# A change to a kernel

A Trainium2 kernel in raw Bass. Each change is traced through the code before it is run; then its result is given, and at the end why.

## The inputs

From the reference program:

~~~python
D_MODEL = 1024
BATCH = 1
SEQ = 1024
DEPTH = 2
DEC_BATCH = 8
DEC_SEQ = 1
PAST_LEN = 256
PAGE_SIZE = 128
N_MIXERS = 2
N_A_LAYERS = (DEPTH + 1) // 2
N_B_LAYERS = DEPTH // 2
WINDOWS = (128, 512, 2048)
DILATIONS = (1, 4, 16)
N_GROUPS = 3
A_HEADS = 8
A_HEAD_DIM = 64
A_BLOCK = 128
R_HEADS = 4
R_QK_DIM = D_MODEL // R_HEADS
R_V_DIM = 2 * R_QK_DIM
R_CHUNK = 128
FFN_HIDDEN = ((8 * D_MODEL + 3 * 256 - 1) // (3 * 256)) * 256
ROPE_THETA = 10000.0
EPS = 1e-6
kernel_name = "dilated_window_retention_hybrid_step"
_drawn_inputs = setup_inputs
def setup_inputs(seed: int = 0) -> dict:
    key = jax.random.key(seed)
    ks = jax.random.split(key, 24)
    f32 = jnp.float32
    def nrm(k, shape, scale):
        return scale * jax.random.normal(k, shape, f32)
    a_width = A_HEADS * A_HEAD_DIM
    r_in = R_HEADS * (2 * R_QK_DIM + 2 * R_V_DIM)
    return {
        "x_prompt": nrm(ks[0], (BATCH, SEQ, D_MODEL), 1.0),
        "x_sample": nrm(ks[1], (DEC_BATCH, DEC_SEQ, D_MODEL), 1.0),
        "cache_kv_g0": nrm(ks[2], (N_A_LAYERS, DEC_BATCH, min(WINDOWS[0], PAST_LEN), 2, A_HEADS, A_HEAD_DIM), 1.0),
        "cache_kv_g1": nrm(ks[3], (N_A_LAYERS, DEC_BATCH, min(WINDOWS[1], PAST_LEN), 2, A_HEADS, A_HEAD_DIM), 1.0),
        "cache_kv_g2": nrm(ks[4], (N_A_LAYERS, DEC_BATCH, min(WINDOWS[2], PAST_LEN), 2, A_HEADS, A_HEAD_DIM), 1.0),
        "state_retention": nrm(ks[5], (N_B_LAYERS, DEC_BATCH, R_HEADS, R_QK_DIM, R_V_DIM), 1.0),
        "mix_norm": 1.0 + nrm(ks[6], (DEPTH, D_MODEL), 0.1),
        "ffn_norm": 1.0 + nrm(ks[7], (DEPTH, D_MODEL), 0.1),
        "a_w_qkv": nrm(ks[8], (N_A_LAYERS, D_MODEL, N_GROUPS * 3 * a_width), D_MODEL ** -0.5),
        "a_q_norm": 1.0 + nrm(ks[9], (N_A_LAYERS, N_GROUPS, A_HEAD_DIM), 0.1),
        "a_k_norm": 1.0 + nrm(ks[10], (N_A_LAYERS, N_GROUPS, A_HEAD_DIM), 0.1),
        "a_w_o": nrm(ks[11], (N_A_LAYERS, a_width, D_MODEL), a_width ** -0.5),
        "r_w_in": nrm(ks[12], (N_B_LAYERS, D_MODEL, r_in), D_MODEL ** -0.5),
        "r_out_norm": 1.0 + nrm(ks[13], (N_B_LAYERS, R_HEADS, R_V_DIM), 0.1),
        "r_w_o": nrm(ks[14], (N_B_LAYERS, R_HEADS * R_V_DIM, D_MODEL), (R_HEADS * R_V_DIM) ** -0.5),
        "f_w_gate": nrm(ks[15], (DEPTH, D_MODEL, FFN_HIDDEN), D_MODEL ** -0.5),
        "f_w_up": nrm(ks[16], (DEPTH, D_MODEL, FFN_HIDDEN), D_MODEL ** -0.5),
        "f_w_down": nrm(ks[17], (DEPTH, FFN_HIDDEN, D_MODEL), FFN_HIDDEN ** -0.5),
    }
def setup_inputs(seed=0):
    import zlib
    import numpy as np
    out = dict(_drawn_inputs(seed))
    spreads = {}
    factors = {'a_q_norm': 2.956}
    for name, (base, spread) in spreads.items():
        noise = np.random.default_rng([zlib.crc32(name.encode()), seed]).standard_normal(out[name].shape)
        drawn = base * np.exp(spread * noise) if base else spread * noise
        out[name] = __import__('jax').numpy.asarray(drawn.astype(out[name].dtype))
    for name, factor in factors.items():
        out[name] = (out[name] * factor).astype(out[name].dtype)
    return out
~~~

## The kernel

This version passes the check below. Parts that the changes do not touch are left out, as marked.

~~~python
from contextlib import ExitStack
import concourse.bass as bass
from concourse import mybir
F32 = mybir.dt.float32
F32R = mybir.dt.float32r
ALU = mybir.AluOpType
ACT = mybir.ActivationFunctionType
AX = mybir.AxisListType
P = 128
D = 1024
KC = D // P
NS, NP = 8, 1024
T = NS + NP
TG = 3
TS = T // TG
MT = 1 + NP // P
UW = 2048
HC = UW // KC
G, H, DH = 3, 8, 64
AW = H * DH
# ... lines 21 to 25 left out
SLOTS = 3
CS = 3
RS = 4
QKV_J, WO_J, FFN_J, R1_J, RO_J = 6 * MT, 8 * TG, 12 + 8 * TG, 12 + 2 * MT + 12, 8 * TG
J_QKV = 0
J_WO = J_QKV + G * QKV_J
J_FFN0 = J_WO + WO_J
J_R1 = J_FFN0 + FG * FFN_J
J_RO = J_R1 + RH * R1_J
J_FFN1 = J_RO + RH * RO_J
U_QKV = 0
U_WO = U_QKV + 6 * G
U_FFN0 = U_WO + 3
U_R1 = U_FFN0 + 3 * FG
U_RO = U_R1 + 6 * RH
U_FFN1 = U_RO + 3 * RH
UNITS = U_FFN1 + 3 * FG
AU = G * NP // P
M_ORDER = (1, 2, 0, 3, 4, 5, 6, 7, 8)
PAIRS = 3 * G
TILES = PAIRS * MT
QB, RW = 3, 3
AT_PIECES = [2 if a // 8 == 2 else 1 for a in range(AU)]
AT_PREV = [1 <= a < 8 or 8 <= a < 16 and a % 2 == 1 for a in range(AU)]
QS = 4
HEAD_ORDER = (2, 4, 3, 5, 0, 6, 1, 7)
TURN_ORDER = (1, 2, 0, 3)
EXP_ORDER = (2, 3, 4, 5, 0, 1, 6, 7)
T_ORDER = (1, 2, 0)
C_ORDER = (2, 3, 4, 5, 6, 7, 0, 1)
OUT_TILES = [(0, 1, 2), (3, 4, 5), (6, 7)]
def free(j, i=0, per=0):
# ... lines 58 to 63 stand in the diff
    return 2 * MT * (n // MT) + 6 * (n % MT // 3) + n % 3 + 4
def tile_stores(n):
    return 4 if M_ORDER[n % MT] == 0 else 1
def stores_to(n, b):
    return sum(tile_stores(x) for x in range(b, n, QB))
def r_stores_to(n, b):
    return sum(4 if x == 6 + M_ORDER.index(0) else 1 for x in range(b, n, RW))
def r_stored(h, n):
    b = n % RW
    return h * (16 * r_stores_to(27, b)) + 16 * (r_stores_to(n, b) + 1)
def tile_columns(m):
    return 0 if m == 0 else NS + P * (m - 1)
def trunk(nc, x, w, c, kv_cache, state_in, y, kv_p, kv_s, ret_p, ret_s, scratch):
    qkv_dram, acc_dram, q_dram, k_dram, v_dram, g_dram = scratch
    ctx = ExitStack()
    def sb(name, shape, dt=F32, scope=None):
        return (scope or ctx).enter_context(nc.sbuf_tensor(name, shape, dt))
    def sem(name):
        return ctx.enter_context(nc.semaphore(name))
    xT = sb("xT", [P, KC, T])
    raw = sb("raw", [P, SLOTS, UW])
    wH = sb("wH", [P, SLOTS, UW], F32R)
    wL = sb("wL", [P, SLOTS, UW], F32R)
    gains = sb("gains", [P, 4, KC])
    small = sb("small", [P, 2])
# ... lines 89 to 91 left out
    ident = sb("ident", [P, P])
    tokn = sb("tokn", [P, 4, MT])
    ron = sb("ron", [P, RH, 4])
    top = ExitStack()
    oH = sb("oH", [P, 4, T], F32R, top)
    oL = sb("oL", [P, 4, T], F32R, top)
    top.close()
    top = ExitStack()
    yH = sb("yH", [P, 4, T], F32R, top)
    yL = sb("yL", [P, 4, T], F32R, top)
    top.close()
    top = ExitStack()
    ropeC = sb("ropeC", [P, MT, DH], scope=top)
    ropeS = sb("ropeS", [P, MT, DH], scope=top)
    qkg = sb("qkg", [P, 2 * G, DH], scope=top)
    junk = sb("junk", [P, AW], scope=top)
# ... lines 108 to 113 left out
    ot = sb("ot", [P, QB, AW], scope=top)
# ... lines 115 to 117 left out
    cosR = sb("cosR", [P, T], scope=top)
    sinR = sb("sinR", [P, T], scope=top)
    B = ExitStack()
    hidH = sb("hidH", [P, 2, T], F32R, B)
    hidL = sb("hidL", [P, 2, T], F32R, B)
    B.close()
    B = ExitStack()
    rw = sb("rw", [P, RW, 2 * TS], scope=B)
    un = sb("un", [P, 4, TS], scope=B)
    xs2 = sb("xs2", [P, KC, NS], scope=B)
    B.close()
    top.close()
    top = ExitStack()
    sb("top", [P, 2 * T], scope=top)
    sb("top_hidden", [P, 4 * T], scope=top)
    gt = sb("gt", [P, 3, TS], scope=top)
    ur = sb("ur", [P, 3, TS], scope=top)
    A = ExitStack()
    hH = sb("hH", [P, KC, T], F32R, A)
    hL = sb("hL", [P, KC, T], F32R, A)
    B = ExitStack()
    xs0 = sb("xs0", [P, KC, NS], scope=B)
    B.close()
    sq = sb("sq", [P, 4, TS], scope=A)
    acc = sb("acc", [P, T], scope=A)
    rt = sb("rt", [P, TG, TS], scope=A)
    A.close()
    A = ExitStack()
    bS = sb("bS", [P, 2, NS, H], scope=A)
    bl = sb("bl", [NS * H, 4], scope=A)
    B = ExitStack()
# ... lines 149 to 162 stand in the diff
    cw = sb("cw", [P, 2, G, H], scope=B2)
    cm = sb("cm", [P, 4, H], scope=B2)
    cp = sb("cp", [P, AW], scope=B2)
    bV = sb("bV", [P, NS, 2, AW], scope=B2)
    B2.close()
    B.close()
    B = ExitStack()
    bP = sb("bP", [NS * H, 2 * P], scope=B)
    bM = sb("bM", [P, NS, NS * H], scope=B)
    bT = sb("bT", [P, 2, NS, NS * H], scope=B)
    bD = sb("bD", [P, AW // 2], scope=B)
    bE = sb("bE", [P, 2, NS], scope=B)
    bA = sb("bA", [P, AW // 2], scope=B)
    B.close()
    A.close()
    A = ExitStack()
    kd = sb("kd", [P, 2, 2, P], scope=A)
    qd = sb("qd", [P, 2, 2, P], scope=A)
    sT = sb("sT", [P, 2, P], scope=A)
    state = sb("state", [P, 2, RV], scope=A)
    rsq = sb("rsq", [P, 4, P], scope=A)
    rr = sb("rr", [P, 2, P], scope=A)
    ry = sb("ry", [P, 2, 4, P], scope=A)
    zS = sb("zS", [P, RS, 2, RV], scope=A)
    zV = sb("zV", [P, RS, RV], scope=A)
# ... lines 188 to 209 left out
    ps = ctx.enter_context(nc.psum_tensor("ps", [P, 8, 512], F32))
# ... lines 211 to 218 left out
    table_loaded = sem("table_loaded")
# ... lines 220 to 225 left out
    stored = [sem(f"stored{b}") for b in range(QB)]
# ... lines 227 to 232 left out
    aqk_loaded = [sem(f"aqk_loaded{b}") for b in range(QS)]
    av_loaded = [sem(f"av_loaded{b}") for b in range(QS)]
# ... lines 235 to 275 left out
    def tok(t):
        return slice(t * TS, (t + 1) * TS)
# ... lines 278 to 281 left out
    with nc.Block() as block:
        @block.gpsimd
        def _(pool):
            for s in range(SLOTS):
                if s == 2:
                    pool.wait_ge(x_loaded[TG - 1], 16)
                if s == 0:
                    pool.dma_start(raw[:, 0, 0:2 * AW], w[0, :, 0:2 * AW]).then_inc(w_first, 16)
                    pool.dma_start(raw[:, 0, 2 * AW:UW], w[0, :, 2 * AW:UW]).then_inc(raw_loaded[0], 16)
# ... lines 291 to 308 left out
            for u in range(3, U_WO + SLOTS):
                pp, part = (u - SLOTS) // 2, (u - SLOTS) % 2
                pool.wait_ge(lo_ready[u % SLOTS], u // SLOTS)
                pool.wait_ge(job_done, 2 * MT * pp + tile_done(M_ORDER.index(0)) - 3 * (1 - part))
# ... lines 313 to 340 left out
                load(h, 0, first)
                load(h, 1, first)
                for ch in range(8):
                    pool.wait_ge(rsq_ready, h * 8 + (ch + 1))
                    pool.tensor_tensor(rsq[:, 0:2, :], rsq[:, 0:2, :], rsq[:, 2:4, :], ALU.add).then_inc(rsq_half, 1)
                    pool.wait_ge(rsq_half, h * 8 + (ch + 1))
                    pool.tensor_tensor(rsq[:, 0, :], rsq[:, 0, :], rsq[:, 1, :], ALU.add).then_inc(rsq_added, 1)
                load(h, 2, first)
            square_sums(3)
            with pool.Fori(first + RH, UNITS // SLOTS) as r:
                for s in range(SLOTS):
                    load(r, s)
        @block.sync
        def _(sp):
            sp.dma_start(gains[:, :, :], c["gains"]).then_inc(x_loaded[0], 16)
            sp.dma_start(xT[:, 0:4, tok(0)], x[:, 0:4, tok(0)]).then_inc(x_loaded[0], 16)
            sp.dma_start(xT[:, 4:KC, tok(0)], x[:, 4:KC, tok(0)]).then_inc(x_second, 16)
            sp.dma_start(xT[:, :, tok(1)], x[:, :, tok(1)]).then_inc(x_loaded[1], 16)
            for dst, src in ((small[:, :], c["small"]), (ident[:, :], c["ident"]),
                             (ropeC[:, :, :], c["ropeC"]), (ropeS[:, :, :], c["ropeS"]), (qkg[:, :, :], c["qkg"])):
                sp.dma_start(dst, src).then_inc(const_loaded, 16)
            sp.dma_start(xT[:, :, tok(2)], x[:, :, tok(2)]).then_inc(x_loaded[2], 16)
            for r, m in enumerate(M_ORDER):
                if r >= 3:
                    sp.wait_ge(row_sum, r - 2)
# ... lines 366 to 374 stand in the diff
                else:
                    sp.wait_ge(drained[n % NB], n // NB + 2)
                dst = qkv_dram[pp // 3, pp % 3, :, :]
                if m == 0:
                    for j in range(4):
                        sp.dma_start(dst[0:NS, j * P:(j + 1) * P], ot[32 * j:32 * j + NS, b, 0:P]).then_inc(stored[b], 16)
                else:
# ... lines 382 to 401 stand in the diff
                        (slice(0, 64), 1, kv_cache[1][b, :, cols].rearrange("(l r) n -> l r n", r=4)[:, 0, :]),
                        (slice(64, 80), 1, kv_cache[2][b, :, cols].rearrange("(l r) n -> l r n", r=16)[:, 0, :]),
                        (slice(80, 83), 1, qkv_dram[:, 1 + s, b, :]))
            def sample_load(b):
                if b >= 2:
                    sp.wait_ge(b_scored, b - 1)
                for part, tl, src in cache_rows(b, 0):
                    sp.dma_start(bK[part, b % 2, tl, :], src).then_inc(b_loaded[b % 2], 16)
                for part, tl, g in ((slice(0, P), 0, 0), (slice(0, 64), 1, 1), (slice(64, 80), 1, 2)):
# ... lines 411 to 419 stand in the diff
                sp.wait_ge(stored[b], 16 * (stores_to(TILES, b) + 1))
            sample_load(0)
            sample_load(1)
            for a in range(AU):
                sp.wait_ge(acc_ready, a + 1)
                for part, dst in pieces(acc_dram[a // 8], a):
                    sp.dma_start(dst, al[part, a % 2, :, :].rearrange("p h n -> p (h n)")).then_inc(acc_stored[a % 2], 16)
                if 1 <= a and a + QS - 1 < AU:
                    at_load(a + QS - 1, (2,), av_loaded)
                if a + QS < AU:
                    at_load(a + QS, (0, 1), aqk_loaded)
                if 2 <= a + 1 < NS:
                    sample_load(a + 1)
                if a == NS + 2:
                    sp.wait_ge(b_scored, NS)
                    sp.dma_start(bM[:, :, :], c["blockmask"]).then_inc(table_loaded, 16)
                    sp.dma_start(bD[:, :], c["diagmask"]).then_inc(table_loaded, 16)
                    sp.dma_start(bE[:, :, :], c["select"]).then_inc(table_loaded, 16)
            for k in range(2):
                sp.wait_ge(acc_stored[k], 16 + 16 * sum(AT_PIECES[k::2]))
            def cb_load(m):
                rows = slice(C_ORDER[m] * P, (C_ORDER[m] + 1) * P)
                sp.dma_start(cb[:, m % CS, :, :, :].rearrange("p g h n -> p g (h n)"),
                             acc_dram[:, rows, :].rearrange("g p n -> p g n")).then_inc(cb_loaded[m % CS], 16)
            def bv_load(b):
                for part, tl, src in cache_rows(b, 1):
                    sp.dma_start(bV[part, b, tl, :], src).then_inc(bv_loaded[b // 2], 16)
# ... lines 447 to 456 left out
            for g in range(G):
                sp.dma_start(kv_s[g][:, 0:kv_s[g].shape[1] - 1, :], kv_cache[g][:, 1:, :]).then_inc(copied, 16)
            for g in range(G):
                n = kv_p[g].shape[0]
                for s in range(2):
                    sp.dma_start(kv_p[g][:, s, :], qkv_dram[g, 1 + s, T - n:T, :]).then_inc(copied, 16)
                    sp.dma_start(kv_s[g][:, kv_s[g].shape[1] - 1, s * AW:(s + 1) * AW], qkv_dram[g, 1 + s, 0:NS, :]).then_inc(copied, 16)
            sp.wait_ge(job_done, J_FFN0)
            sp.dma_start(cosR[:, :], c["cosR"]).then_inc(table_loaded, 16)
            sp.dma_start(sinR[:, :], c["sinR"]).then_inc(table_loaded, 16)
            sp.dma_start(ron[:, :, :], c["ron"]).then_inc(table_loaded, 16)
            def r1_stores(h):
# ... lines 469 to 476 left out
                for v, m in enumerate(M_ORDER):
                    sp.wait_ge(v_ready, h * MT + (v + 1))
# ... lines 479 to 496 left out
            def chunk_load(h, ch):
                k, c_ = ch % RS, chunk_slot(ch)
                head = bass.ds(h, 1)
                cols = slice(NS + ch * P, NS + (ch + 1) * P)
# ... lines 501 to 527 left out
            def chunk_loads(h, first=False):
# ... lines 529 to 531 left out
                if first:
                    sp.dma_start(eye[:, :, :, :], c["eye"]).then_inc(table_loaded, 16)
                    sp.dma_start(gsel[:, :], c["gsel"]).then_inc(table_loaded, 16)
# ... lines 535 to 573 left out
            sp.wait_ge(copied, 16 * (G + 4 * G + TG - 1 + KC))
# ... lines 575 to 578 left out
        def _(act):
# ... lines 580 to 605 left out
            for k in range(KC):
# ... lines 607 to 612 left out
                if k < 4:
                    hi = act.activation(wH[:, 0, k * AW:(k + 1) * AW], raw[:, 0, k * AW:(k + 1) * AW], ACT.Copy)
# ... lines 615 to 624 left out
            for n in range(TILES):
                pp, m, b = n // MT, M_ORDER[n % MT], n % NB
                if n % MT == 0:
                    cut_hi(2 * pp + 2, 2 * MT * pp)
                if n % MT == 6:
                    cut_hi(2 * pp + 3, 2 * MT * pp + 15)
                if n < MT and n + 3 < MT:
# ... lines 632 to 634 left out
                if pp % 3 < 2:
# ... lines 636 to 643 left out
                    if n < MT:
# ... lines 645 to 650 left out
                else:
                    if n == 2 * MT:
                        act.wait_ge(tok_ready, 1)
                    act.wait_ge(stored[n % QB], 16 * (stores_to(n, n % QB) + 1))
                    act.activation(ot[:, n % QB, 0:heads * DH], ps[:, b, 0:heads * DH], ACT.Copy, scale=tokn[:, 2, m:m + 1]).then_inc(drained[b], 1)
                if n == MT - 1:
                    act.activation(tokn[:, 3, :], tokn[:, 0, :], ACT.Sqrt, scale=1.0 / EPS).then_inc(tok_root, 1)
            for b in range(QB):
                act.wait_ge(stored[b], 16 * (stores_to(TILES, b) + 1))
            for b in range(NB):
                act.sem_inc(drained[b], G * QKV_J // NB - len(range(b, TILES, NB)))
            def queries(f):
                act.wait_ge(q_turned, f + 1)
                if f:
                    act.wait_ge(s_done, 2 * f)
                act.activation(aq[:, :, :], ps[:, 0, :].rearrange("p (c t) -> p c t", c=4), ACT.Copy).then_inc(aq_ready, 1)
            def exps(f, xs):
                for x in xs:
                    w_ = sc[:, f % 2, x, (0 if AT_PREV[f] else P):2 * P]
                    act.activation(w_, w_, ACT.Exp, bias=al[:, f % 2, x, DH:DH + 1],
                                   accum_out=al[:, f % 2, x, DH + 1:DH + 2]).then_inc(p_ready, 1)
            def turned_odd(a, n):
                q = TURN_ORDER[n]
                act.wait_ge(p_turned, 4 * a + n + 1)
                src = ps[:, 7, :].rearrange("p (x h t) -> p x h t", x=2, h=2)
                if AT_PREV[a]:
# ... lines 677 to 683 stand in the diff
            queries(0)
            queries(1)
            exps_half(0, 0)
            exps_half(0, 1)
            for a in range(AU):
                turned_odd(a, 1)
                turned_odd(a, 3)
                if a + 2 < AU:
                    queries(a + 2)
                if a + 1 < AU:
                    exps_half(a + 1, 0)
                    exps_half(a + 1, 1)
            act.wait_ge(b_step, 2)
            act.activation(bP[:, 0:211], bP[:, 0:211], ACT.Exp, bias=bl[:, 0:1], accum_out=bl[:, 1:2]).then_inc(b_exp, 1)
            cut_hi(U_WO + 2, J_WO)
            def tile_exp(m):
                act.wait_ge(c_max, 3 * m + 3)
                act.activation(cw[:, m % 2, :, :], cw[:, m % 2, :, :], ACT.Exp).then_inc(cw_exp, 1)
            tile_exp(0)
            for m in range(NP // P):
                act.wait_ge(c_step, 4 * m + 4)
                for hh in range(H):
                    part = cb[:, m % CS, 2, hh, 0:DH]
                    mult = act.activation(part, part, ACT.Copy, scale=cw[:, m % 2, 2, hh:hh + 1])
                mult.then_inc(cw_exp, 1)
                if m + 1 < NP // P:
                    tile_exp(m + 1)
                if m:
                    act.wait_ge(co_turned, m)
                    cols = slice(NS + C_ORDER[m - 1] * P, NS + (C_ORDER[m - 1] + 1) * P)
                    act.activation(oH[:, :, cols], ps[:, 6, :].rearrange("p (c t) -> p c t", c=4), ACT.Copy).then_inc(o_hi, 1)
            act.wait_ge(co_turned, NP // P)
            cols = slice(NS + C_ORDER[-1] * P, NS + (C_ORDER[-1] + 1) * P)
# ... lines 717 to 746 left out
            def r1_head(h, first):
                def unit_cut(u):
                    cut_hi(U_R1 + u + 2, J_R1 + (0, 6, 12, 12 + 15, 12 + 2 * MT, 18 + 2 * MT)[u], h, 6, R1_J)
# ... lines 750 to 754 left out
                if first:
                    act.wait_ge(ms_done, 1)
                    act.activation(tokn[:, 3, :], ps[:, 6, 0:2 * MT].rearrange("p (m a) -> p m a", a=2)[:, :, 0], ACT.Sqrt, bias=epsb,
# ... lines 758 to 771 left out
                for u in range(2):
                    unit_cut(4 + u)
                    for q in range(6):
                        jj = 12 + 2 * MT + u * 6 + q
                        act.wait_ge(drained[jj % NB], drain(J_R1 + jj, h, R1_J))
                        act.activation(rw[:, n % RW, 0:TS], rw[:, n % RW, 0:TS], ACT.Silu).then_inc(silu_done, 1)
                        if first and u == 0 and q == 0:
                            act.wait_ge(table_loaded, 16 * 8)
# ... lines 780 to 844 left out
        def _(pe):
# ... lines 846 to 850 left out
            def token_sums():
                for m in range(MT):
                    c0 = tile_columns(m)
                    for p0, p1 in [(0, P)] if m else [(32 * j, 32 * j + 32) for j in range(4)]:
                        mm = pe.matmul(ps[p0:p1, 6, 2 * m:2 * m + 2], acc[:, c0:c0 + p1 - p0], ones[:, 0:2], start=True, stop=True)
                mm.then_inc(ms_done, 1)
# ... lines 857 to 859 left out
            def passes(out, lhs, rhs, base=None):
                n = len(lhs)
                for k in range(n):
                    if base is not None:
                        pe.wait_ge(h_lo, base + k + 1)
                    for q, (a, b) in enumerate(((0, 0), (0, 1), (1, 0))):
                        mm = pe.matmul(out, lhs[k][a], rhs[k][b], start=(k == 0 and q == 0), stop=(k == n - 1 and q == 2))
                return mm
# ... lines 868 to 870 left out
            def tile_part(s, part, m, b, xs, base=None):
                c0 = tile_columns(m)
                if m == 0:
                    for kc in range(part * 4, part * 4 + 4):
                        for j in range(4):
                            mm = pe.matmul(ps[32 * j:32 * j + NS, b, 0:P], xs[:, kc, :], raw[:, s, kc % 4 * AW + j * P:kc % 4 * AW + (j + 1) * P],
                                           start=(kc == 0), stop=(kc == KC - 1))
                    return mm
                for kc in range(part * 4, part * 4 + 4):
                    if base is not None:
                        pe.wait_ge(h_lo, base + kc + 1)
                    if base == 0 and part:
                        pe.wait_ge(dve_first, kc - 2)
                    for q, (x_, w_) in enumerate(((hH, wH), (hH, wL), (hL, wH))):
                        mm = pe.matmul(ps[:, b, :], x_[:, kc, c0:c0 + P], w_[:, s, kc % 4 * AW:(kc % 4 + 1) * AW],
                                       start=(kc == 0 and q == 0), stop=(kc == KC - 1 and q == 2))
                return mm
# ... lines 888 to 901 left out
                            passes(ps[:, b, 0:TS], wv, [[x_[:, k, tok(t)] for x_ in (oh, ol)] for k in range(4)])\
                                .then_inc(job_done, 1)
                            j += 1
                            if n and j - j0 == 2 * KC + 4:
                                sums(n, 0)
                if n:
                    sums(n, 1)
            pe.wait_ge(dve_first, 1)
            for _ in range(24):
                pe.matmul(ps[:, 7, 0:P], ones[:, :], ones[:, :], start=True, stop=True)
            for pp in range(PAIRS):
                for a in range(3):
                    for part in range(2):
                        if a == 0 and pp:
                            unit_ready(2 * pp + part)
                        for n in range(MT * pp + 3 * a, MT * pp + 3 * a + 3):
                            m, b = M_ORDER[n % MT], n % NB
                            if part == 0:
                                if pp == 0 and n > 3:
                                    pe.wait_ge(h_lo, ((tile_columns(m) + P - 1) // TS + 1) * KC)
                                pe.wait_ge(drained[b], n // NB + 1)
                            tile_part((2 * pp + part) % SLOTS, part, m, b, xs0, {0: 0, 3: KC}.get(n)).then_inc(job_done, 1)
            def turn(f):
                k = f % QS
                pe.wait_ge(aqk_loaded[k], 32 * sum(AT_PIECES[k:f + 1:QS]))
# ... lines 927 to 938 stand in the diff
                pe.wait_ge(ak_ready, f + 1)
                if f:
                    pe.wait_ge(s_masked, 4 * f)
                for n, x in enumerate(HEAD_ORDER):
                    rows = slice(x // 4 * DH, (x // 4 + 1) * DH)
                    if n == 4 and f >= 2:
                        pe.wait_ge(acc_ready, f - 1)
                    for hf in ((0, 1) if AT_PREV[f] else (1,)):
                        mm = pe.matmul(ps[:, 2 + x // 2, (x % 2) * 256 + hf * P:(x % 2) * 256 + (hf + 1) * P],
                                       aq[rows, x % 4, :], ak[rows, (f + 1 + hf) % 2, x % 4, :], start=True, stop=True)
                    if n in (3, 7):
                        mm.then_inc(s_done, 1)
            def turn_p(a, n):
                q = TURN_ORDER[n]
                pe.wait_ge(p_ready, 8 * a + 2 * n + 2)
                if a or n >= 2:
                    pe.wait_ge((pt_ready, pt_ready2)[n % 2], 2 * a + n // 2)
                for x in (2 * q, 2 * q + 1):
                    for hf in ((0, 1) if AT_PREV[a] else (1,)):
                        mm = pe.transpose(ps[:, 6 + n % 2, (x % 2) * 256 + hf * P:(x % 2) * 256 + (hf + 1) * P],
                                          sc[:, a % 2, x, hf * P:(hf + 1) * P], ident[:, :])
                mm.then_inc(p_turned, 1)
            def values(a):
                k = a % QS
                halves = (0, 1) if AT_PREV[a] else (1,)
                pe.wait_ge(av_loaded[k], 16 * sum(AT_PIECES[k:a + 1:QS]))
                if a + 1 < AU:
                    pe.wait_ge(s_masked, 4 * (a + 1) + 3)
                for n, q in enumerate(TURN_ORDER):
                    pe.wait_ge((pt_ready, pt_ready2)[n % 2], 2 * a + n // 2 + 1)
                    for x in (2 * q, 2 * q + 1):
# ... lines 970 to 976 stand in the diff
                pe.wait_ge(drained[b], drain(J_WO - NB + b))
            turn(0)
            scores(0)
            turn(1)
            for a in range(AU):
                if a + 1 < AU:
                    scores(a + 1)
                for n in range(4):
                    turn_p(a, n)
                if a + 2 < AU:
                    turn(a + 2)
                values(a)
            pe.wait_ge(b_scored, NS)
            pe.wait_ge(acc_ready, AU)
            pe.transpose(ps[0:64, 3, 0:P], bS[:, 0, :, :].rearrange("p b h -> p (b h)"), ident[:, :])
            pe.transpose(ps[0:64, 3, P:P + 83], bS[0:83, 1, :, :].rearrange("p b h -> p (b h)"), ident[0:83, 0:83]).then_inc(b_turned, 1)
            pe.wait_ge(b_step, 4)
            pe.transpose(ps[:, 4, 0:64], bP[:, 0:P], ident[0:64, 0:64])
            pe.transpose(ps[0:83, 4, 64:128], bP[:, P:P + 83], ident[0:64, 0:64]).then_inc(b_pturned, 1)
            def combined(m):
                pe.wait_ge(co_ready, m + 1)
                if m:
                    pe.wait_ge(o_lo, m)
                for p in range(4):
                    mm = pe.transpose(ps[:, 6, p * P:(p + 1) * P], cp[:, p * P:(p + 1) * P], ident[:, :])
                mm.then_inc(co_turned, 1)
# ... lines 1003 to 1005 left out
                for rows, tl in ((slice(0, P), 0), (slice(0, 83), 1)):
                    for half in range(2):
                        mm = pe.matmul(ps[64 * half:64 * half + 64, 7, 0:AW // 2], bT[rows, tl, m, :], bV[rows, m, tl, half * (AW // 2):(half + 1) * (AW // 2)],
                                       start=(m == 0 and tl == 0), stop=(m == NS - 1 and tl == 1))
                if m == NS - 1:
                    mm.then_inc(b_pv, 1)
            def mixed(n):
# ... lines 1013 to 1018 left out
                if n == 14:
                    pe.wait_ge(b_diag, 1)
                    for p in range(4):
                        mm = pe.matmul(ps[:, 7, p * NS:(p + 1) * NS], bA[:, p % 2 * P:(p % 2 + 1) * P], bE[:, p // 2, :], start=True, stop=True)
                    mm.then_inc(b_out, 1)
# ... lines 1024 to 1058 left out
            def r1_head(h, first):
                jj = 0
                for u in (0, 1, 2, 4, 5):
                    s = unit_ready(U_R1 + u, h, 6)
                    if u == 2:
                        for a in range(3):
                            for part in range(2):
                                if a == 0 and part == 1:
                                    unit_ready(U_R1 + 3, h, 6)
                                for v in range(3 * a, 3 * a + 3):
                                    if part == 0 and v < NB:
                                        bank_free(J_R1 + 12 + v, h, R1_J)
                                    if part == 0 and v >= NB:
                                        pe.wait_ge(v_ready, h * MT + (v - NB + 1))
                                    tile_part((U_R1 + 2 + part) % SLOTS, part, M_ORDER[v], v % NB, xs2).then_inc(job_done, 1)
                        jj += 2 * MT
                    else:
                        if u == 4:
                            pe.wait_ge(v_ready, h * MT + (MT - 2))
                        for x, t in enumerate(T_ORDER):
                            for f in range(2):
# ... lines 1080 to 1084 left out
                                if u == 4 and x == 0:
                                    pe.wait_ge(v_ready, h * MT + (MT - 1 + f))
# ... lines 1087 to 1092 left out
            def ro_head(h, last):
                for q in range(NB):
                    pe.wait_ge(drained[q], free(J_RO + q, h, RO_J))
                def keys(ch):
# ... lines 1097 to 1100 left out
                    for f in range(2):
                        mm = pe.transpose(ps[:, 0, f * P:(f + 1) * P], rkT[:, c_, f, :], ident[:, :])
                    mm.then_inc(k_up, 1)
                    pe.wait_ge(sT_ready, h * 8 + (ch + 1))
                    for f in range(2):
                        mm = pe.matmul(ps[:, 1, 0:P], rkT[:, c_, f, :], rqT[:, c_, f, :], start=(f == 0), stop=(f == 1))
                    mm.then_inc(rs_done, 1)
# ... lines 1108 to 1112 left out
                def samples(b):
# ... lines 1114 to 1117 left out
                    for f in range(2):
                        for j in range(4):
                            mm = pe.matmul(ps[32 * j:32 * j + 32, 7, 0:P], zm[:, f, b, :], zS[:, b % RS, f, j * P:(j + 1) * P],
                                           start=(b == 0 and f == 0), stop=(b == NS - 1 and f == 1))
                    mm.then_inc(z_read, 1)
                keys(0)
                for ch in range(8):
# ... lines 1125 to 1136 left out
                    for f in range(2):
                        mm = pe.matmul(ps[:, 2 + f, :], kd[:, k, f, :], rv[:, chunk_slot(ch), :], start=(ch == 0), stop=True, skip_group_check=True)
                    mm.then_inc(up_done, 1)
                    pe.wait_ge(sT_ready, h * 8 + (ch + 2))
                    for e in range(4):
                        mm = pe.matmul(ps[:, 4 + k, e * P:(e + 1) * P], rv[:, chunk_slot(ch), e * P:(e + 1) * P], sT[:, k, :],
                                       start=(ch == 0), stop=True, skip_group_check=True)
                    mm.then_inc(ro_done, 1)
# ... lines 1145 to 1149 left out
                def before(n):
# ... lines 1151 to 1154 left out
                    if n == 2:
                        pe.wait_ge(st_ready, h * 16 + 16)
                        pe.wait_ge(zl_step, h * 2 + 1)
                        pe.wait_ge(table_loaded, 16 * 10)
# ... lines 1159 to 1161 left out
                    if n == 5:
# ... lines 1163 to 1165 left out
                        pe.transpose(ps[:, 6, 0:P], zo[:, :], ident[:, :]).then_inc(zo_turned, 1)
# ... lines 1167 to 1176 left out
        def _(dve):
# ... lines 1178 to 1195 left out
            for b in range(QB):
                dve.sem_inc(stored[b], 16)
# ... lines 1198 to 1204 left out
            def samples_scaled(part):
                k4 = slice(part * 4, part * 4 + 4)
                tt(xs0[:, k4, :], xT[:, k4, 0:NS], gains[:, 0, k4].rearrange("p (k a) -> p k a", a=1).broadcast_to([P, 4, NS]), ALU.mult)
            def block_low(u, k):
                cols = slice(k * AW, (k + 1) * AW)
# ... lines 1210 to 1236 left out
            for n in range(TILES):
                pp, m, b = n // MT, M_ORDER[n % MT], n % NB
                if n % MT == 0:
                    cut_lo(2 * pp + 2)
                if n % MT == 6:
                    cut_lo(2 * pp + 3)
                if n < MT:
# ... lines 1244 to 1247 left out
                if n == MT:
# ... lines 1249 to 1251 left out
                    continue
                k, heads = qk_tiles % 2, 2 if m == 0 else H
                dve.wait_ge(root_q, qk_tiles + 1)
                dve.reciprocal(ri[:, k, 0:heads], rq[:, k, 0:heads]).then_inc(rope_step, 1)
                dve.wait_ge(rope_step, steps + 1)
                for h in range(heads):
                    stt(out=qn[:, h, :], in0=ps[:, b, h * DH:(h + 1) * DH], scalar=ri[:, k, h:h + 1],
                        in1=qkg[:, pp // 3 * 2 + pp % 3, :], op0=ALU.mult, op1=ALU.mult)\
                        .then_inc(drained[b] if h == heads - 1 else rope_step, 1)
                steps += heads
                dve.wait_ge(rope_step, steps)
                dve.wait_ge(drained[b], n // NB + 2)
                tt(qc[:, 0:heads, :], qn[:, 0:heads, :], ropeC[:, m:m + 1, :].broadcast_to([P, heads, DH]), ALU.mult).then_inc(rope_step, 1)
                for a in range(2):
                    tt(qs[:, 0:heads, a * 32:(a + 1) * 32], qn[:, 0:heads, (1 - a) * 32:(2 - a) * 32],
                       ropeS[:, m:m + 1, a * 32:(a + 1) * 32].broadcast_to([P, heads, 32]), ALU.mult).then_inc(rope_step, 1)
                steps += 3
                dve.wait_ge(rope_step, steps)
                dve.wait_ge(stored[n % QB], 16 * (stores_to(n, n % QB) + 1))
                tt(ot[:, n % QB, 0:heads * DH].rearrange("p (h d) -> p h d", h=heads), qc[:, 0:heads, :], qs[:, 0:heads, :], ALU.add)\
                    .then_inc(rope_done, 1)
                qk_tiles += 1
            def keys(f):
                dve.wait_ge(k_turned, f + 1)
                dve.tensor_copy(ak[:, f % 2, :, :], ps[:, 1, :].rearrange("p (c t) -> p c t", c=4)).then_inc(ak_ready, 1)
# ... lines 1277 to 1282 stand in the diff
                       mask.rearrange("p (x w) -> p x w", x=1).broadcast_to([P, 2, 2 * P - w0]), ALU.add).then_inc(s_masked, 1)
            def maxima(f, half):
                k, w0 = f % 2, 0 if AT_PREV[f] else P
                if half == 0:
                    dve.wait_ge(acc_stored[k], 16 + 16 * sum(AT_PIECES[k:f:2]))
                dve.wait_ge(s_masked, 4 * f + 2 * half + 2)
                for q in TURN_ORDER[2 * half:2 * half + 2]:
                    x = slice(2 * q, 2 * q + 2)
                    mx = dve.tensor_reduce(al[:, k, x, DH:DH + 1], sc[:, k, x, w0:2 * P], AX.X, ALU.max, negate=True)
                mx.then_inc(m_ready, 1)
            def turned_even(a, n):
                q = TURN_ORDER[n]
                dve.wait_ge(p_turned, 4 * a + n + 1)
                src = ps[:, 6, :].rearrange("p (x h t) -> p x h t", x=2, h=2)
                if AT_PREV[a]:
                    dve.tensor_copy(pt[:, 2 * q:2 * q + 2, :, :], src).then_inc(pt_ready, 1)
                else:
                    dve.tensor_copy(pt[:, 2 * q:2 * q + 2, 1, :], src[:, :, 1, :]).then_inc(pt_ready, 1)
            def sample_scores(b):
                for tl, n, done in ((0, P, b_red), (1, 83, b_scored)):
# ... lines 1303 to 1309 stand in the diff
                maxima(0, half)
            keys(1)
            for a in range(AU):
                if a + 1 < AU:
                    masked(a + 1, 0)
                turned_even(a, 0)
                if a + 1 < AU:
                    masked(a + 1, 1)
                turned_even(a, 2)
                if a + 2 < AU:
                    keys(a + 2)
                if a + 1 < AU:
                    maxima(a + 1, 0)
                    maxima(a + 1, 1)
                dve.wait_ge(pv_done, a + 1)
                dve.tensor_copy(al[:, a % 2, :, 0:DH], ps[:, 2, :].rearrange("p (x d) -> p x d", x=H)).then_inc(acc_ready, 1)
                if 1 <= a <= NS:
                    sample_scores(a - 1)
            def low_o(m):
                dve.wait_ge(o_hi, m + 1)
                cols = slice(NS + C_ORDER[m] * P, NS + (C_ORDER[m] + 1) * P)
                tt(oL[:, :, cols], ps[:, 6, :].rearrange("p (c t) -> p c t", c=4), oH[:, :, cols], ALU.subtract).then_inc(o_lo, 1)
            def weights(m):
                c_, k = m % CS, m % 2
                dve.wait_ge(cb_loaded[c_], 16 * (m // CS + 1))
                tt(cm[:, 0, :], cb[:, c_, 0, :, DH], cb[:, c_, 1, :, DH], ALU.min).then_inc(c_max, 1)
# ... lines 1336 to 1338 left out
                tt(cw[:, k, :, :], cm[:, 1:2, :].broadcast_to([P, G, H]), cb[:, c_, :, :, DH], ALU.subtract).then_inc(c_max, 1)
            def normed_weights(m):
# ... lines 1341 to 1348 left out
                tt(cw[:, k, :, :], cw[:, k, :, :], cm[:, 3:4, :].broadcast_to([P, G, H]), ALU.mult).then_inc(c_step, 1)
# ... lines 1350 to 1359 left out
            dve.wait_ge(table_loaded, 16 * 5)
# ... lines 1361 to 1410 left out
            tt(bA[:, :], ps[:, 7, 0:AW // 2], bD[:, :], ALU.mult).then_inc(b_diag, 1)
# ... lines 1412 to 1462 left out
            def r1_head(h, first):
                n = 0
                for u, scale in ((0, 1.0), (1, RQ ** -0.5)):
                    cut_lo(U_R1 + u + 2, h, 6)
                    for x, t in enumerate(T_ORDER):
# ... lines 1468 to 1472 left out
                        if first and u == 0:
                            recip(2, x)
                            dve.wait_ge(table_loaded, 16 * 8)
# ... lines 1476 to 1501 left out
                for u in range(2, 6):
# ... lines 1503 to 1505 left out
                    for q in range(6):
                        jj = 12 + 2 * MT + (u - 4) * 6 + q
                        n = 6 + MT + (u - 4) * 6 + q
# ... lines 1509 to 1514 left out
            def ro_head(h, last):
# ... lines 1516 to 1526 left out
                def y_low(ch):
                    dve.wait_ge(y_hi, h * 8 + (ch + 1))
                    cols = slice(NS + ch * P, NS + (ch + 1) * P)
# ... lines 1530 to 1539 left out
                for ch in range(8):
# ... lines 1541 to 1545 left out
                    if ch == 0:
                        dve.wait_ge(zqg_loaded, h * 48 + 48)
                        dve.wait_ge(table_loaded, 16 * 10)
                        for f in range(2):
                            for r in range(4):
                                mm = tt(zm[:, f, :, r * NS:(r + 1) * NS], zq[:, 0, f, :].rearrange("p (a b) -> p b a", a=1).broadcast_to([P, NS, NS]),
                                        eye[:, :, r, :], ALU.mult)
                            mm.then_inc(zm_ready, 1)
# ... lines 1554 to 1593 left out
def weight_units(a_w_qkv, a_w_o, r_w_in, r_w_o, f_w_gate, f_w_up, f_w_down):
# ... lines 1595 to 1613 left out
    def wide(w, c0):
        for half in range(2):
            put(w[half * 4 * P:(half + 1) * 4 * P, c0:c0 + AW].reshape(4, P, AW).transpose(1, 0, 2))
    for c0 in range(0, 3 * G * AW, AW):
# ... lines 1618 to 1631 left out
def tables():
    import numpy as np
    f = np.float32
    def angles(pos, half):
        inv = (10000.0 ** (-np.arange(half, dtype=f) / f(half)).astype(np.float64)).astype(f)
# ... lines 1637 to 1641 left out
    cols = np.stack([np.arange(P) % 32] + [tile_columns(m) + np.arange(P) for m in range(1, MT)], 1)
# ... lines 1643 to 1645 left out
    out["cosR"], out["sinR"] = cos.T, sin.T
    i = np.arange(P)
    ok_self = i[None, :] <= i[:, None]
    out["maskP"] = np.where(np.concatenate([i[None, :] >= i[:, None], ok_self], 1), 0.0, -1e38)
    out["maskD"] = np.where(ok_self & (i[None, :] // 64 == i[:, None] // 64), 0.0, -1e38)
    out["ident"] = np.eye(P)
# ... lines 1652 to 1666 left out
    diagonal = h[:, None] == np.arange(AW)[None, :] // DH
    out["diagmask"] = np.concatenate([diagonal[:, :AW // 2], diagonal[:, AW // 2:]], 0)
# ... lines 1669 to 1671 left out
def kernel(x_prompt, x_sample, cache_kv_g0, cache_kv_g1, cache_kv_g2, state_retention,
# ... lines 1673 to 1689 left out
    x_in = given("x", x.T.reshape(KC, P, T).transpose(1, 0, 2))
# ... lines 1691 to 1695 left out
    qk = np.stack([np.asarray(a_q_norm)[0], np.asarray(a_k_norm)[0]], 1).reshape(2 * G, DH)
    c["qkg"] = given("qkg", np.broadcast_to(qk[None], (P, 2 * G, DH)))
    c["ron"] = given("ron", np.asarray(r_out_norm)[0].reshape(RH, 4, P).transpose(2, 0, 1))
    caches = [np.asarray(a)[0] for a in (cache_kv_g0, cache_kv_g1, cache_kv_g2)]
    kv_cache = [given(f"cache{g}", a.reshape(NS, -1, 2 * AW)) for g, a in enumerate(caches)]
    state_in = given("state_in", np.asarray(state_retention)[0])
    y = result("y", (P, KC, T))
    keep = (128, 512, 1024)
    kv_p = [result(f"kv_p{g}", (keep[g], 2, AW)) for g in range(G)]
    kv_s = [result(f"kv_s{g}", (NS, a.shape[1], 2 * AW)) for g, a in enumerate(caches)]
    ret_p = result("ret_p", (RH, RQ, RV))
    ret_s = result("ret_s", (NS, RH, RQ, RV))
    scratch = (kept("qkv_rows", (G, 3, T, AW)), kept("acc_rows", (G, NP, H * (DH + 2))), kept("q_cols", (RH, P, 2, T)),
               kept("k_cols", (RH, P, 2, T)), kept("v_rows", (RH, T, RV)), kept("g_cols", (RH, P, 4, T)))
    trunk(nc, x_in, w, c, kv_cache, state_in, y, kv_p, kv_s, ret_p, ret_s, scratch)
    r = run_bass_kernel_spmd(nc, [arrays], core_ids=[0]).results[0]
    rows = r["y"].transpose(1, 0, 2).reshape(D, T).T
    out = [rows[NS:][None], rows[:NS][:, None]]
    for g in range(G):
# ... lines 1715 to 1719 left out
~~~

## The check

Each version is built for the chip and then run in the instruction-level simulator with its race detector on. The run must end, and the outputs must be finite and agree with the reference within bounds. A version can fail by a data race, a semaphore race, a deadlock, NaN or inf, wrong values, a read of memory that it has not written, or a refusal by the build. The simulator fills memory that was never written with NaN and refuses most reads of bytes that still belong to an earlier tile.

## Change 1, to the kernel above

~~~diff
--- before.py
+++ after.py
@@ -58,6 +58,8 @@
     return i * (per // NB) + (j // NB + 1)
 def drain(j, i=0, per=0):
     return i * (per // NB) + (j // NB + 2)
+def unit_slot(a):
+    return QS - 1 - a % QS
 def chunk_slot(ch):
     return (ch + RS - 1) % RS
 def tile_done(n):
@@ -149,14 +151,15 @@
     bK = sb("bK", [P, 2, 2, AW], scope=B)
     bQ = sb("bQ", [P, 2, 2, AW], scope=B)
     B2 = ExitStack()
-    maskP = sb("maskP", [P, 2 * P], scope=B2)
     maskD = sb("maskD", [P, P], scope=B2)
-    qkv = sb("qkv", [P, QS, 3, AW], scope=B2)
     aq = sb("aq", [P, 4, P], scope=B2)
     ak = sb("ak", [P, 2, 4, P], scope=B2)
     sc = sb("sc", [P, 2, H, 2 * P], scope=B2)
     pt = sb("pt", [P, H, 2, P], scope=B2)
     al = sb("al", [P, 2, H, DH + 2], scope=B2)
+    sb("pad_attention", [P, 460], scope=B2)
+    qkv = sb("qkv", [P, QS, 3, AW], scope=B2)
+    maskP = sb("maskP", [P, 2 * P], scope=B2)
     B2.close()
     B2 = ExitStack()
     cb = sb("cb", [P, CS, G, H, DH + 2], scope=B2)
@@ -366,9 +369,28 @@
                 for part in ([slice(32 * j, 32 * j + 32) for j in range(4)] if m == 0 else [slice(0, P)]):
                     rows = slice(0, 32) if m == 0 else slice(tile_columns(m), tile_columns(m) + P)
                     sp.dma_start(xr[part, r % 3, :], c["x_rows"][rows, :]).then_inc(xr_loaded[r % 3], 16)
+            def pieces(src, a):
+                g, i = a // 8, a % 8
+                if g == 0:
+                    return [(slice(0, P), src[i * P:(i + 1) * P, :])]
+                if g == 1:
+                    return [(slice(0, P), src.rearrange("(l r) n -> r l n", r=4)[i // 2, i % 2 * P:(i % 2 + 1) * P, :])]
+                by_residue = src.rearrange("(l r) n -> r l n", r=16)
+                return [(slice(q * 64, (q + 1) * 64), by_residue[2 * i + q, :, :]) for q in range(2)]
+            def at_load(a, tensors, loaded):
+                for s in tensors:
+                    for part, src in pieces(qkv_dram[a // 8, s, NS:T, :], a):
+                        sp.dma_start(qkv[part, unit_slot(a), s, :], src).then_inc(loaded[a % QS], 16)
             qk_tiles = 0
             for n in range(TILES):
                 pp, m, b = n // MT, M_ORDER[n % MT], n % QB
+                if n == TILES - MT:
+                    for q in range(QB):
+                        sp.wait_ge(stored[q], 16 * (stores_to((G - 1) * 3 * MT, q) + 1))
+                    for a in range(2):
+                        at_load(a, (0, 1), aqk_loaded)
+                        at_load(a, (2,), av_loaded)
+                    sp.dma_start(maskP[:, :], c["maskP"]).then_inc(table_loaded, 16)
                 if pp % 3 < 2:
                     qk_tiles += 1
                     sp.wait_ge(rope_done, qk_tiles)
@@ -382,20 +404,7 @@
                     sp.dma_start(dst[tile_columns(m):tile_columns(m) + P, :], ot[:, b, :]).then_inc(stored[b], 16)
             sp.wait_ge(job_done, J_WO)
             sp.wait_ge(rope_done, G * 2 * MT)
-            sp.dma_start(maskP[:, :], c["maskP"]).then_inc(table_loaded, 16)
             sp.dma_start(maskD[:, :], c["maskD"]).then_inc(table_loaded, 16)
-            def pieces(src, a):
-                g, i = a // 8, a % 8
-                if g == 0:
-                    return [(slice(0, P), src[i * P:(i + 1) * P, :])]
-                if g == 1:
-                    return [(slice(0, P), src.rearrange("(l r) n -> r l n", r=4)[i // 2, i % 2 * P:(i % 2 + 1) * P, :])]
-                by_residue = src.rearrange("(l r) n -> r l n", r=16)
-                return [(slice(q * 64, (q + 1) * 64), by_residue[2 * i + q, :, :]) for q in range(2)]
-            def at_load(a, tensors, loaded):
-                for s in tensors:
-                    for part, src in pieces(qkv_dram[a // 8, s, NS:T, :], a):
-                        sp.dma_start(qkv[part, a % QS, s, :], src).then_inc(loaded[a % QS], 16)
             def cache_rows(b, s):
                 cols = slice(s * AW, (s + 1) * AW)
                 return ((slice(0, P), 0, kv_cache[0][b, :, cols]),
@@ -411,9 +420,7 @@
                     n = part.stop - part.start
                     sp.dma_start(bQ[part, b % 2, tl, :], qkv_dram[g, 0, b, :].partition_broadcast(n)).then_inc(b_loaded[b % 2], 16)
                 sp.dma_start(bQ[80:83, b % 2, 1, :], qkv_dram[:, 0, b, :]).then_inc(b_loaded[b % 2], 16)
-            for b in range(QB):
-                sp.wait_ge(stored[b], 16 * (stores_to((G - 1) * 3 * MT, b) + 1))
-            for a in range(QS):
+            for a in range(2, QS):
                 at_load(a, (0, 1), aqk_loaded)
                 at_load(a, (2,), av_loaded)
             for b in range(QB):
@@ -677,7 +684,7 @@
                     act.activation(pt[:, 2 * q:2 * q + 2, :, :], src, ACT.Copy).then_inc(pt_ready2, 1)
                 else:
                     act.activation(pt[:, 2 * q:2 * q + 2, 1, :], src[:, :, 1, :], ACT.Copy).then_inc(pt_ready2, 1)
-            act.wait_ge(table_loaded, 32)
+            act.wait_ge(table_loaded, 16)
             def exps_half(a, half):
                 act.wait_ge(m_ready, 2 * a + half + 1)
                 exps(a, EXP_ORDER[4 * half:4 * half + 4])
@@ -927,12 +934,12 @@
                 if f:
                     pe.wait_ge(ak_ready, f)
                 for p in range(4):
-                    mm = pe.transpose(ps[:, 1, p * P:(p + 1) * P], qkv[:, k, 1, p * P:(p + 1) * P], ident[:, :])
+                    mm = pe.transpose(ps[:, 1, p * P:(p + 1) * P], qkv[:, unit_slot(f), 1, p * P:(p + 1) * P], ident[:, :])
                 mm.then_inc(k_turned, 1)
                 if f:
                     pe.wait_ge(aq_ready, f)
                 for p in range(4):
-                    mm = pe.transpose(ps[:, 0, p * P:(p + 1) * P], qkv[:, k, 0, p * P:(p + 1) * P], ident[:, :])
+                    mm = pe.transpose(ps[:, 0, p * P:(p + 1) * P], qkv[:, unit_slot(f), 0, p * P:(p + 1) * P], ident[:, :])
                 mm.then_inc(q_turned, 1)
             def scores(f):
                 pe.wait_ge(aq_ready, f + 1)
@@ -970,7 +977,7 @@
                         hd = 2 * (x % 4) + x // 4
                         for hf in halves:
                             mm = pe.matmul(ps[:, 2, x * DH:(x + 1) * DH], pt[:, x, hf, :],
-                                           qkv[:, (k - 1 + hf) % QS, 2, hd * DH:(hd + 1) * DH],
+                                           qkv[:, unit_slot(a - 1 + hf), 2, hd * DH:(hd + 1) * DH],
                                            start=(hf == halves[0]), stop=(hf == 1))
                 mm.then_inc(pv_done, 1)
             for b in range(NB):
@@ -1277,6 +1284,8 @@
             def masked(f, half):
                 w0 = 0 if AT_PREV[f] else P
                 mask = maskD[:, :] if f >= 16 else maskP[:, w0:2 * P]
+                if f == 16 and half == 0:
+                    dve.wait_ge(table_loaded, 32)
                 dve.wait_ge(s_done, 2 * f + half + 1)
                 for q in TURN_ORDER[2 * half:2 * half + 2]:
                     tt(sc[:, f % 2, 2 * q:2 * q + 2, w0:2 * P], ps[:, 2 + q, :].rearrange("p (x w) -> p x w", x=2)[:, :, w0:2 * P],
@@ -1303,7 +1312,7 @@
                     dve.wait_ge(b_prod, 2 * b + tl + 1)
                     dve.tensor_reduce(bS[0:n, tl, b, :], bK[0:n, b % 2, tl, :].rearrange("p (h d) -> p h d", h=H), AX.X, ALU.add)\
                         .then_inc(done, 1)
-            dve.wait_ge(table_loaded, 32)
+            dve.wait_ge(table_loaded, 16)
             keys(0)
             for half in range(2):
                 masked(0, half)
~~~

### Trace

1. The hunks in order.
   - `unit_slot(a)` returns 3 - a%4 and replaces `a % QS` as the slot of `qkv`.
   - Scope B2: `maskP` and `qkv` move to the end, behind a 460-float pad.
   - `pieces` and `at_load` move up. At n == TILES - MT the sync queue waits on `stored`, loads units 0 and 1, and loads `maskP` (+16 on `table_loaded`).
   - `maskP` leaves the place after `job_done >= J_WO`. `maskD` stays there.
   - The `stored` waits for the groups move with it, and the later loop becomes `range(2, QS)`.
   - ScalarE: `table_loaded` 32 becomes 16.
   - TensorE: `turn` and `values` index by `unit_slot`.
   - VectorE: a wait of 32 at f == 16, and the opening wait goes from 32 to 16.

2. Placement, in bytes from the base of scope A. `hH` is 0 to 33024 and `hL` 33024 to 66048. `xs0` is 66048 to 66304. `sq`, `acc`, `rt` end at 71552, 75680, 79808. In the new B2, `bS` ends at 512, `bl` 528, `bK` 8736, `bQ` 16928, `maskD` 17440, `aq` 19488, `ak` 23584, `sc` 39968, `pt` 48160, `al` 52384 and the pad 54224. `qkv` ends at 78816 and `maskP` at 79840, 32 bytes past the old end of the scope. With this packing the peak grows by only 32 bytes.

3. Do the early loads hit live projection operands? Unit 0 goes to slot 3, 72672 to 78816. Unit 1 goes to slot 2, 66528 to 72672. `maskP` follows. All lie above `hL` and 224 bytes past `xs0`. Beneath are `sq`, `acc` and `rt`, the work space of the normalisation. Before n = 72 the sync queue has waited for `rope_done` of tile 71, which comes after that tile's matmuls and all earlier VectorE tiles. Some users of `sq` and `rt` stand in left-out lines. The printed ones belong before the first tiles or to later phases.

4. Slots 1 and 0 cover 54240 to 66528, so they overlap `hL` and `xs0`. Units 2 and 3 use them after `sp.wait_ge(job_done, J_WO)`, with J_WO = 3*54 = 162, every projection half-tile. That wait closes the overlap.

5. Slot arithmetic. Units 0, 1, 2, 3, 4 take slots 3, 2, 1, 0, 3. For a = 1, `values` reads slots 3 and 2, which hold units 0 and 1. For a = 23 it reads only slot 0, since `AT_PREV[23]` is False. For a = 0 only hf = 1 is used, giving slot 3. Unit a+3's values replace those of a-1 after `acc_ready >= a+1`, which follows `pv_done` of a. The renaming is a bijection, consistent in load and read.

6. DRAM sources. Units 0 and 1 read group 0, stored by tiles 0 to 26. The wait covers `stores_to(54, q)`, tiles 0 to 53. Can partial increments of a later store meet it? Each new writer of `ot[:, b]` first waits `stored[b] >= 16 * (stores_to(n, b) + 1)`, so one tile's stores per buffer are in flight, and by tile 72 tiles up to 68 have landed. The threshold is sound.

7. The ScalarE wait falls from 32 to 16. The old value also implied that the projections had ended, because both mask loads came after `job_done`. `queries(0)` writes `aq` inside `hH`. It first waits `q_turned >= 1`, raised by transposes behind all projection matmuls on TensorE, and matmuls complete in program order per the Trainium skill's TensorE page. `ak` waits on `k_turned` likewise, `sc` on `s_done`, and `al` on `s_masked`. Banks 0 and 1 are guarded by the loop over `drained[b]` before `turn(0)`. These overlays stay ordered.

8. Later tenants of B2. `cb` begins at 16928 and now lies over `maskD`, `aq`, `ak` and part of `sc`. `cb_load` and `bv_load` are defined after both `acc_stored` waits, which cover all 24 units. `acc_ready` 24 follows the last `pv_done`, so every attention read is over.

9. `table_loaded`. Increments: `maskP` +16 at n = 72; `maskD` +16 after `job_done` and `rope_done`. Waits: ScalarE and VectorE at 16 before the first unit, VectorE at 32 before f = 16. Question: can `maskD` help to meet the wait for 16? Between the two issues the sync queue waits for `drained`, `job_done` and `rope_done`. None is raised by anything that waited for `maskP`, since the waits for 16 come after VectorE's and ScalarE's projection work. Nothing holds `maskD` back until `maskP` has landed.

10. By hand: `maskP` may have given 15 of its 16 increments, its last engine still writing, when `maskD` is issued. One early increment of `maskD` makes 16. VectorE passes `dve.wait_ge(table_loaded, 16)` and `masked(0, 0)` may read unfinished rows of `maskP`. The Trainium skill's DMA page describes this: engines finish independently, and two DMAs in flight on one semaphore let a wait pass before the first has landed. It also says completion is not FIFO per issuing engine. The nine tiles between the issues make it unlikely in time, but give no order.

11. Do other users of this semaphore have the same form? The wait for 16 * 5 covers the masks and the three tables. Those tables are issued after `b_scored >= NS`. VectorE raises that by the end of unit 8, before the new f == 16 wait. So `blockmask`, `diagmask` and `select` may now be issued before anyone waited for 32. Their increments can then meet the 32 wait too, with `maskD` unfinished. In the old code the first wait for 32 preceded `b_scored`. The trigger a == NS + 2 = 10 confirms that the tables are issued around unit 10, well before f = 16.

12. Weighing. Slots, byte ranges, DRAM order and overlays hold. The faults are on `table_loaded`: the wait for 16 can be met by `maskP` or `maskD`, and the wait for 32 by `maskD` or the three tables. The missing order exists on every schedule, and a detector that follows order should meet the wait for 16 first. A data race on `maskP` would be only its consequence. The forecast is a semaphore race.

Verdict before the run: it fails with a semaphore race (chance of passing: 7 in 100).

### Result

The version passed the check. It also gave the right result on a Trainium2 chip.

## Why change 1 passed

A near version failed with a data race:

~~~text
RaceCondition: Single-core race (core 0)
WRITE(maskP) without proper synchronization with prior op READ(hL) which is PE instruction #1874, but this WRITE is only synchronized with PE instructions through #1816. The current op is SDMA packets on HWDGE queue of SP (qSPDynamicHW) engines 0,1,2,3,4,5,6,7,8,9,10,11,12,13,14,15 (#124 on engine 0).
Prior Instruction I-6406 :  PE Matmult out=[dt.float32@ps_set+512:[[4096, 128], [1, 512]]] in=[dt.float32r@wH_set+4608:[[6144, 128], [1, 512]], dt.float32r@hL_set+5296:[[8256, 128], [1, 128]]] start_tensor_calc=False stop_tensor_calc=False tile_size=(128, 128) tile_position=(0, 0) 
[cut]
~~~

From that version to this one:

~~~diff
--- before.py
+++ after.py
@@ -159,6 +159,6 @@
     al = sb("al", [P, 2, H, DH + 2], scope=B2)
     sb("pad_attention", [P, 460], scope=B2)
+    qkv = sb("qkv", [P, QS, 3, AW], scope=B2)
     maskP = sb("maskP", [P, 2 * P], scope=B2)
-    qkv = sb("qkv", [P, QS, 3, AW], scope=B2)
     B2.close()
     B2 = ExitStack()
~~~

The riskiest access is the early DMA into attention buffers while the last projection tiles still read `hL`. At `if n == TILES - MT:` the sync queue writes units 0 and 1 and `maskP` without waiting for those matmuls. Placement keeps this right. `hL` covers bytes 33024 to 66048 and `xs0` ends at 66304. With `qkv` allocated before `maskP`, `unit_slot` puts units 0 and 1 in slots 3 and 2, from byte 66528 up, and `maskP` lies at 78816 to 79840.

The near version swaps the two allocations. `maskP` then starts at 54240, which is 21216 bytes or 5304 floats into `hL`. The message names `hL_set+5296`, which is kc 5 at column 136, tile 2's columns. Slots 3 and 2 would still start above 66304 there, at 67552, so only `maskP` collides.

The shared `table_loaded` count also holds. The sync queue stores tile 75 only after its `drained` wait. ScalarE raised that after waiting for tile 72's store, issued behind `maskP` on the same queue over 16 engines. By the Trainium skill's DMA page, each engine's increment lands only after that engine's earlier writes. `maskP` has therefore landed before `maskD` is issued.

The deciding rule, no overlapping write without order, comes from the check; the addresses come from the code.

The trace in hindsight. Step 9 went wrong: "None is raised by anything that waited for `maskP`". It looked only for direct waits on `table_loaded`. The printed chain runs through `act.wait_ge(stored[n % QB], 16 * (stores_to(n, n % QB) + 1))` for n = 75 and then `sp.wait_ge(drained[n % NB], n // NB + 2)`. Step 10's case of 15 increments plus an early one from `maskD` cannot occur, because `maskD` is not yet issued. The page's hazard is real, but needs both DMAs in flight.

Step 11 fails likewise. The tables are issued after `acc_ready` 11. Before that, later `qkv` loads, queued behind `maskD` and spread over 16 engines, were waited for in full, so `maskD` had landed. Step 12 built the forecast on these two false steps. The passing version therefore has neither fault by this argument.

Steps 2 to 4 found the placement that decides the case, every early destination above `hL` and at least 224 bytes past `xs0`, and were right.

To carry over. When two DMAs on one queue share a semaphore, look between their issues for a fully awaited DMA covering the same engines before calling the first wait ambiguous. When a load is moved ahead of a phase's end, compute the byte range of each early destination against the buffers still being read.
